# A change to a kernel

A Trainium2 kernel in raw Bass. Each change is traced through the code before it is run; then its result is given, and at the end why.

## The inputs

From the reference program:

~~~python
D_MODEL = 1024
BATCH = 1
SEQ = 512
DEPTH = 1
MEM_LEN = 256
N_HEADS_MLA = 8
QK_NOPE_DIM = 64
QK_ROPE_DIM = 32
QK_HEAD_DIM = QK_NOPE_DIM + QK_ROPE_DIM
V_HEAD_DIM = 64
Q_LORA_RANK = 3 * D_MODEL // 8
KV_LORA_RANK = D_MODEL // 4
MLA_WIDTH = N_HEADS_MLA * V_HEAD_DIM
CONV_WIDTH = D_MODEL // 2
CONV_K = 3
N_HEADS_MEM = 4
MEM_HEAD_DIM = 128
MEM_WIDTH = N_HEADS_MEM * MEM_HEAD_DIM
N_BRANCH = 3
ROPE_BASE = 10000.0
Q_BLOCK = 128
EPS = 1e-6
IN_SIZES = (Q_LORA_RANK, KV_LORA_RANK, QK_ROPE_DIM,
            CONV_WIDTH, CONV_WIDTH, CONV_WIDTH,
            MEM_WIDTH,
            MLA_WIDTH, CONV_WIDTH, MEM_WIDTH,
            N_BRANCH * D_MODEL)
IN_WIDTH = sum(IN_SIZES)
HEAD_DIM = 64
N_FOX_HEADS = 8
N_DIL_HEADS = 8
FOX_WIDTH = N_FOX_HEADS * HEAD_DIM
DIL_WIDTH = N_DIL_HEADS * HEAD_DIM
MIX_WIDTH = FOX_WIDTH + DIL_WIDTH
IN_WIDTH_2 = 3 * FOX_WIDTH + N_FOX_HEADS + 3 * DIL_WIDTH
DILATION_PATTERNS = ((128, 1), (512, 4), (2048, 16))
RMS_EPS = 1e-6
def setup_inputs(seed=0):
    out = dict(first_inputs(seed))
    for name, value in second_inputs(seed + 1).items():
        if name != "x":
            out[name + "_2"] = value
    return out
def setup_inputs(seed=0):
    import zlib
    import numpy as np
    out = dict(_drawn_inputs(seed))
    spreads = {}
    factors = {'q_norm_g': 5.464,
     'kv_norm_g': 4.503,
     'q_head_g': 5.471,
     'k_head_g': 5.435,
     'mem_norm_g': 4.305,
     'mem_q_g': 5.167,
     'mem_k_g': 5.284,
     'conv_b': 3.089,
     'norm1_g_2': 4.041,
     'b_forget_2': 50.408,
     'norm2_g_2': 2.898}
    for name, (base, spread) in spreads.items():
        noise = np.random.default_rng([zlib.crc32(name.encode()), seed]).standard_normal(out[name].shape)
        drawn = base * np.exp(spread * noise) if base else spread * noise
        out[name] = __import__('jax').numpy.asarray(drawn.astype(out[name].dtype))
    for name, factor in factors.items():
        out[name] = (out[name] * factor).astype(out[name].dtype)
    return out
~~~

## The kernel

This version passes the check below. Parts that the changes do not touch are left out, as marked.

~~~python
from contextlib import ExitStack
import numpy as np
import concourse.bass as bass
from concourse import mybir
F32 = mybir.dt.float32
F32R = mybir.dt.float32r
BF16 = mybir.dt.bfloat16
U32 = mybir.dt.uint32
I32 = mybir.dt.int32
ALU = mybir.AluOpType
ACT = mybir.ActivationFunctionType
AX = mybir.AxisListType
P = 128
D = 1024
KD = D // P
T = 512
TB = T // P
MEM = 256
MB = MEM // P
HEADS = 8
QL, KVL = 3, 2
NOPE, ROPE = 64, 32
QKD = NOPE + ROPE
HALF = ROPE // 2
# ... lines 25 to 49 left out
for _name, _k in (("norm", 8), ("qn", 3), ("kvn", 2), ("qh", 1), ("kh", 1), ("cw", 12), ("cb", 4), ("memn", 8),
                  ("mq", 1), ("mk", 1), ("bg", 24), ("norm1", 8), ("norm2", 8), ("bf", 1), ("invf", 1), ("eps", 1)):
    COLS[_name] = _n
    _n += _k
NCOLS = _n
CN = {}
_n = 0
for _name, _k in (("ident", 128), ("negid", 128), ("ones", 128), ("rot", 128), ("iota", 128), ("iota16", 16),
                  ("msf", 128), ("mtf", 128), ("msd", 512), ("mtd", 512), ("cnt", 512)):
    CN[_name] = _n
    _n += _k
NCONST = _n
NKEEP = CN["msf"]
LOADS = []
PROJ = []
STEPS = []
TEMPS = {}
KEPT_R = []
POST_OF = []
def build_schedule():
    if STEPS:
        return
    def load(kind, i, n):
        LOADS.append((kind, i, n))
        return len(LOADS) - 1
    def proj(kind, i, loads, temp=False):
        n = len(PROJ)
        PROJ.append((kind, i, loads))
        if temp:
            TEMPS[n] = len(TEMPS)
            POST_OF.append(None)
        STEPS.append(("proj", n))
        return n
    posts = [0]
    def post(kind, i, ns):
        posts[0] += 1
        for n in ns:
            POST_OF[TEMPS[n]] = posts[0]
        STEPS.append(("post", kind, i, ns, posts[0]))
    def tile(kind, i, k, m, temp=False):
        return proj(kind, i, [load(kind, i, k * m)], temp)
# ... lines 91 to 97 stand in the diff
        n = len(PROJ)
        for k in range(KD - 2):
            part(n, k, k + 1)
            part(n + 1, k, k + 1)
        for i in range(2):
            tile(kind, i, KD, P)
    conv_ns = []
    def conv_part(c):
        conv_ns.append(tile("conv", c, KD, P, True))
        if 2 <= c < 2 + KD:
            STEPS.append(("mem_squares", c - 2))
        if c == 3:
            post("conv", 0, conv_ns[-4:])
        elif c % 4 == 3:
            late.append((c // 4, conv_ns[-4:]))
    late = []
    def late_posts():
        while late:
            post("conv", *late.pop(0))
    for k in range(1, KD - 1):
        STEPS.append(("sum", "x", k))
    STEPS.append(("norm", "x"))
    STEPS.append(("high_h", "x"))
    STEPS.append(("angles",))
    side_by_side("lat")
    for i in range(2, QL + KVL):
        tile("lat", i, KD, P)
    tile("kpe", 0, KD, QKD)
    STEPS.append(("cast",))
    STEPS.append(("rope_tables",))
    STEPS.append(("sq", "kvl"))
    conv_part(0)
    STEPS.append(("norm", "kvl"))
    STEPS.append(("sq", "ql"))
    conv_part(1)
    STEPS.append(("norm", "ql"))
    L = load("uv", 0, KVL * 512)
    for tb in range(TB):
        proj("uv", tb, [L])
    def normed(kind, h):
        pairs = [("qm", i) for i in range(MEM_HEADS)] + [("mk", i) for i in range(MEM_HEADS)]
        n = pairs.index((kind, h)) - 1
        key = {"qm": "mq", "mk": "mk"}[pairs[n][0]] + str(pairs[n][1]) if n >= 0 else None
# ... lines 141 to 171 left out
    def columns(a, kb):
        STEPS.append(("X", a, kb))
        STEPS.append(("L", a, kb))
# ... lines 175 to 282 left out
    for j in range(ATT2):
        a = 12 + j
        for i in range(TB):
# ... lines 286 to 288 left out
            STEPS.append(("L", a, i))
# ... lines 290 to 329 left out
SPLIT = ("lat", "kpe", "conv", "gate", "qm", "r", "br", "wo", "wf", "v2", "qk2", "wo2", "wq")
PHASES = (("x", KD), ("b", 12), ("y", KD), ("x2", KD), ("o", KD), ("h2", KD))
def norm_shape(key):
    if key in ("x", "x2", "h2"):
# ... lines 334 to 336 left out
    if key == "ql":
        return QL, QL * P, T
    if key == "kvl":
        return KVL, KVL * P, T
# ... lines 341 to 344 left out
    return 1, QKD, T
def program(nc, t_in, out):
    build_schedule()
    ctx = ExitStack()
    with ctx:
# ... lines 350 to 359 left out
        blocks = place("blocks", LOW, [SB - LOW], F32)
# ... lines 361 to 393 left out
        NW = 5
        ring = region(o, NW * 1024, NW)
        o += NW * 1024
# ... lines 397 to 427 left out
        lat = region(o, 6 * T, 6)
        o += 6 * T
        km1_off = o
        km1 = region(o, 2 * T, 2)
# ... lines 432 to 436 left out
        memgate = lat[:, 0:4, :]
# ... lines 438 to 498 left out
        bank = [ctx.enter_context(nc.psum_tensor(f"bank{i}", [P, T], F32)) for i in range(8)]
# ... lines 500 to 518 left out
        s_w = [sem(f"weights_in_slot{i}") for i in range(NW)]
        s_proj = sem("projections_done")
        s_evac = sem("projections_evacuated")
        s_post = sem("post_steps_done")
        s_sq = sem("squares_ready")
# ... lines 524 to 528 left out
        s_aux = sem("aux_bank_written")
# ... lines 530 to 594 left out
        s_eo = sem("expert_outputs_done")
        s_eb = sem("output_banks_done")
        s_root = sem("final_roots_done")
        s_ea = sem("expert_outputs_added")
        s_gf = sem("final_gain_loaded")
        s_fin = sem("final_rows_ready")
        s_fsq = sem("final_squares_done")
        s_out = sem("output_stored")
        NORMS = [s[1] for s in STEPS if s[0] == "norm"]
        norm_no = {k: i + 1 for i, k in enumerate(NORMS)}
        sq0, n = {}, 0
        for k in NORMS:
            if k != "mem":
                sq0[k] = n
                n += norm_shape(k)[0]
        sums = {"x": 0, "x2": KD - 2, "h2": 2 * (KD - 2)}
        pi = {(k, i): n for n, (k, i, _) in enumerate(PROJ)}
        evacuated = [not (kind == "v2" and i % 4 < 3) for kind, i, _ in PROJ]
        def ev(n):
            return sum(evacuated[:n + 1])
        auxi, n = {}, 0
        for s in STEPS:
            if s[0] == "norm":
                auxi[("norm", s[1])] = n
                n += 1
            elif s[0] == "rope":
                auxi["rope"] = n
                n += 1
        tiles = [s for s in STEPS if s[0] in ("S", "X")]
        first2 = next(i for i, s in enumerate(tiles) if s[1] >= 12)
        def ring_of(i):
            if i < first2:
                return i - 3, scb[i % 3]
            r = i - first2
            before = i - 5 if r >= 5 else first2 - 1 - (first2 - 1 - r) % 3 if r < 3 else -1
            return before, scb2[r % 5]
        tile_no = {s: i for i, s in enumerate(tiles)}
        tile_bank = {s: ring_of(i)[1] for i, s in enumerate(tiles)}
        tile_before = {s: ring_of(i)[0] for i, s in enumerate(tiles)}
        s_no = {s[1:]: i + 1 for i, s in enumerate(x for x in tiles if x[0] == "S")}
        x_no = {s[1:]: i + 1 for i, s in enumerate(x for x in tiles if x[0] == "X")}
        w_no = {s[1:]: i + 1 for i, s in enumerate(x for x in STEPS if x[0] == "W")}
# ... lines 637 to 643 stand in the diff
        last_use = {}
        for n, (_, _, loads) in enumerate(PROJ):
            for L in loads:
                last_use[L] = n
        kept_count, kept_in = {}, [0] * NE
        for n in KEPT_R:
            kept_in[TEMPS[n] % NE] += 1
            kept_count[n] = kept_in[TEMPS[n] % NE]
        temp_of = {j: n for n, j in TEMPS.items()}
        last_x = max(n for n, p in enumerate(PROJ) if p[0] in ("lat", "kpe", "conv", "gate", "qm", "r"))
        slots, came_before, place_after = {}, {}, {}
        users = {True: [], False: []}
        for n, (kind, i, loads) in enumerate(PROJ):
            if (kind, i) in (("lat", 2), ("wq", 2)):
                slots[n] = 2
                came_before[n] = None if kind == "lat" else n - 3
                place_after[n] = -1 if kind == "lat" else n - 3
            elif kind in SPLIT:
                same = users[kind in ("br", "wf")]
                slots[n] = len(same) % 2
                came_before[n] = same[-2] if len(same) >= 2 else None
                after = came_before[n] if len(same) >= 2 else -1 if kind != "br" else n - 2
                if loads[0] >= NW:
                    was, c, _ = LOADS[loads[0] - NW]
                    by_chunk = was == "mv" and c < 3
                    after = max(after, min(last_use[loads[0] - NW] + (not by_chunk), n - 1))
                place_after[n] = after
                same.append(n)
        UNITS = sorted(place_after, key=lambda n: (place_after[n], n))
        unit = {n: u for u, n in enumerate(UNITS)}
        split_after = {}
        for u, n in enumerate(UNITS):
            split_after.setdefault(place_after[n], []).append(u)
        assert split_after[-1] == [0, 1, 2]
        def flat(u, part):
            n = UNITS[u]
            if PROJ[n][0] in ("br", "wf"):
                return B2[slots[n]][:, part]
            return (U2_third[:, part] if slots[n] == 2 else U2[:, slots[n], part]).rearrange("p k e -> p (k e)")
        H_NO = {"x": 0, "x2": 1, "h2": 2}
        parts0 = {key: sum(n for _, n in PHASES[:i]) for i, (key, _) in enumerate(PHASES)}
        def unit_size(u):
            kind = PROJ[UNITS[u]][0]
            return KD * 8 if kind == "wf" else KD * QKD if kind == "kpe" else 4 * P if kind == "br" else KD * P
        def row_tile(tb, dh):
            return tb if dh == 0 else (tb + 1) % TB + TB
        ROW_BANKS = (2, 7, 3, 4)
        def n_keys(a):
            return MB if HEADS <= a < 12 else TB
        def q0(a, kb):
            return kb * P if a >= 12 else 0
        def at_least(eng, sem, value):
            if not isinstance(value, int) or value > 0:
                eng.wait_ge(sem, value)
        def rounds(eng, n, body, first=False, last=False):
            a, b = int(first), n - int(last)
            if first:
                body(0, False)
            if b > a:
                with eng.Fori(a, b) as it:
                    body(it, False)
            if last:
                body(n - 1, True)
        block = ctx.enter_context(nc.Block())
        @block.sync
        def _(sp):
            for c in range(4):
                sp.dma_start(xT[:, 2 * c:2 * c + 2, :], t_in["xT"][:, 2 * c:2 * c + 2, :]).then_inc(s_x[c], 16)
                if c == 0:
                    sp.dma_start(const, t_in["const"][:, 0:NKEEP]).then_inc(s_const, 16)
                    sp.dma_start(cols, t_in["cols"]).then_inc(s_par, 16)
            def weights(L):
                kind, i, n = LOADS[L]
                if L >= NW:
                    was, c, _ = LOADS[L - NW]
                    if was == "mv" and c < 3:
                        sp.wait_ge(s_chunk, c + 1)
                    else:
                        sp.wait_ge(s_proj, last_use[L - NW] + 1)
                if kind == "uq":
                    w = ring[:, L % NW, 0:n].rearrange("p (k m) -> p k m", m=P)
# ... lines 725 to 730 stand in the diff
                sp.dma_start(gates[4 * c:4 * c + 4].rearrange("i p t -> p i t"),
                             zeros.rearrange("p (i t) -> p i t", i=4)).then_inc(s_zero, 16)
            def keep_r(j):
                n = KEPT_R[j]
                slot = TEMPS[n] % NE
                sp.wait_ge(s_evac, ev(n))
                sp.dma_start(raw_r[j], ebuf[:, slot, :]).then_inc(s_rkept[slot], 16)
            def r_back(j):
                n = KEPT_R[j]
                sp.wait_ge(s_rkept[TEMPS[n] % NE], 16 * kept_count[n])
                if j < NR:
                    sp.wait_ge(s_proj, last_x + 1)
                else:
                    sp.wait_ge(s_post, post_no[("rb", j - NR)])
                sp.dma_start(rgate[:, j % NR, :], raw_r[j]).then_inc(s_rback[j % NR], 16)
            r_load = {L: i for L, (kind, i, _) in enumerate(LOADS) if kind == "r"}
            first_br = next(L for L, (kind, _, _) in enumerate(LOADS) if kind == "br")
            sp.wait_ge(s_zset, 1)
            for L in range(len(LOADS)):
                weights(L)
                if L - NW in r_load:
                    keep_r(r_load[L - NW])
                if 0 <= L - first_br - 2 < 3 * KD:
                    r_back(L - first_br - 2)
                if NW <= L < NW + NKEYS // 4:
                    zero_gates(L - NW)
                if L == NW - 1:
                    sp.dma_start(craw, t_in["const"][:, NKEEP:NCONST]).then_inc(s_raw, 16)
                    sp.dma_start(pos_i[NOPE:QKD, :], t_in["pos"].to_broadcast([ROPE, T])).then_inc(s_pos, 16)
                    sp.dma_start(memT, t_in["memT"]).then_inc(s_mem, 16)
                    sp.wait_ge(s_par, 16)
                    for p0, p1 in ((NOPE, NOPE + HALF), (NOPE + HALF, NOPE)):
                        sp.dma_start(col("bf", 0, p0, p0 + HALF),
                                     t_in["cols"][p1:p1 + HALF, COLS["qh"]:COLS["qh"] + 1],
                                     allow_slow_non_contiguous=True).then_inc(s_swap, 16)
                if LOADS[L][:2] == ("wq", 3):
                    sp.wait_ge(s_proj, pi[("wo2", KD - 1)] + 1)
                    sp.dma_start(sk, t_in["sk"]).then_inc(s_sk, 16)
            def load_u(e, slot):
                at_least(sp, s_ulo, e - 3)
                sp.dma_start(UR[:, slot, :], t_in["uT"][bass.ds(e, 1)].rearrange("s p n -> p (s n)"))\
# ... lines 772 to 778 left out
            def tile(e, slot=None):
                slot = e % 4 if slot is None else slot
                keep(e, slot)
                load_u(e + 4, slot)
            def load_values(m, e, slot):
                at_least(sp, s_vlo, m - 3)
                sp.dma_start(VR[:, slot, :], t_in["v"][bass.ds(e, 1)].rearrange("s p n -> p (s n)"))\
# ... lines 786 to 794 left out
            sp.wait_ge(s_proj, pi[("wo2", KD - 1)] + 1)
# ... lines 796 to 825 left out
            sp.dma_start(gf, t_in["gf"].to_broadcast([P, D])).then_inc(s_gf, 16)
# ... lines 827 to 836 left out
        def _(pool):
# ... lines 838 to 840 left out
            def low_weights(u):
# ... lines 842 to 848 left out
                nc.gpsimd.tensor_tensor(flat(u, 1)[:, 0:n], ring[:, loads[0] % NW, 0:n],
                                        flat(u, 0)[:, 0:n].bitcast(F32), ALU.subtract).then_inc(s_wlo, 1)
            def key_bias(j):
# ... lines 852 to 856 left out
                src = zsm[j:j + 1, 2, :] if j < 8 else t_in["bias"][j - 8:j - 7, :]
                pool.dma_start(K2[NOPE:NOPE + 1, j % 4, :], src).then_inc(s_kb[j % 4], 16)
            def second_block_buffers(lows):
# ... lines 860 to 862 left out
                nc.gpsimd.memset(Q2[NOPE:NOPE + 1, :, :], 1.0).then_inc(s_init2, 1)
# ... lines 864 to 875 left out
            for s in STEPS:
# ... lines 877 to 879 left out
                elif s[0] == "proj":
                    for u in split_after.get(s[1], []):
# ... lines 882 to 922 left out
            v_rows = t_in["v"].rearrange("a b d -> (a b) d")
# ... lines 924 to 937 left out
        def _(pe):
# ... lines 939 to 943 left out
            def proj(n, part=None):
                kind, i, loads = PROJ[n]
                k_begin = begun.get(n, 0)
# ... lines 947 to 949 left out
                if n >= 2 and k_begin == 0:
                    pe.wait_ge(s_evac, ev(n - 2))
# ... lines 952 to 955 left out
                else:
                    for L in loads:
                        pe.wait_ge(s_w[L % NW], arrives[L])
                ps = pj[n % 2]
                w = ring[:, loads[0] % NW, :]
                def run(nk, m, rhs, N=T):
                    for k in range(k_begin, min(k_end, nk)):
                        last = mm(ps[0:m, 0:N], w[:, k * m:(k + 1) * m], rhs(k),
                                  start=(k == 0), stop=(k == nk - 1))
                    return last
                def split(m, nk=KD):
                    u = unit[n]
                    phase = {"lat": "x", "br": "b", "wo": "y", "wf": "x2", "wo2": "o", "wq": "h2"}.get(kind)
                    first = i < 3 if kind == "br" else i == 0
                    x_low = {"br": ol, "wo": yl, "wo2": ol}.get(kind, hl)
                    for k in range(k_begin, min(k_end, nk)):
# ... lines 972 to 975 left out
                        for j, (part, x) in enumerate(((0, high), (0, x_low[:, t, :]), (1, high))):
                            last = mm(ps[0:m, :], flat(u, part)[:, k * m:(k + 1) * m], x,
                                      start=(k == 0 and j == 0), stop=(k == nk - 1 and j == 2))
                    return last
                def values():
                    u = unit[n]
                    c = i % 4
                    if i == 0:
                        pe.wait_ge(s_Ph, x_no[(HEADS + MEM_HEADS - 1, MB - 1)])
                        pe.wait_ge(s_O, O_no[HEADS + MEM_HEADS - 1])
                    for tb in range(TB):
                        if i == 4:
                            if tb < TB - 1:
                                pe.wait_ge(s_vfree, tb + 1)
                            else:
                                pe.wait_ge(s_evac, ev(pi[("v2", 3)]))
                        for k in range(2):
                            t = 2 * c + k
                            if i < 4:
                                pe.wait_ge(s_hl, parts0["x2"] + t + 1)
                            for j, (part, x) in enumerate(((0, hh), (0, hl), (1, hh))):
                                last = mm(bank[3 + tb][:, :], x[:, t, tb * P:(tb + 1) * P],
                                          flat(u, part)[:, k * T:(k + 1) * T],
                                          start=(t == 0 and j == 0), stop=(t == KD - 1 and j == 2))
                        if c == 3 and tb < TB - 1:
                            last.then_inc(s_vb, 1)
                    return last
                def tok(lhs, nk, chunk):
                    for k in range(nk):
                        L = loads[k // chunk]
                        last = mm(ps[:, :], lhs(k), ring[:, L % NW, (k % chunk) * T:(k % chunk + 1) * T],
                                  start=(k == 0), stop=(k == nk - 1))
                        if kind == "mv" and i == MB - 1 and k % chunk == chunk - 1 and k < nk - 1:
                            last.then_inc(s_chunk, 1)
                    return last
                if kind == "v2":
                    last = values()
                elif kind in SPLIT:
                    last = split(8 if kind == "wf" else QKD if kind == "kpe" else P, 4 if kind == "br" else KD)
                elif kind == "uq":
                    pe.wait_ge(s_norm, norm_no["ql"])
# ... lines 1017 to 1023 stand in the diff
                elif kind == "mk":
                    pe.wait_ge(s_norm, norm_no["mem"])
                    last = run(KD, P, lambda k: memT[:, k, :], N=MEM)
                elif kind == "mv":
                    pe.wait_ge(s_norm, norm_no["mem"])
                    last = tok(lambda k: memT[:, k, i * P:(i + 1) * P], KD, 2)
                if not part:
                    last.then_inc(s_proj, 1)
            def sum_squares(key, k):
                nk, width, N = norm_shape(key)
                i, j = auxi[("norm", key)], sq0[key] + k
                if k == 0:
                    need_aux(i)
                rows = min(width, P)
                pe.wait_ge(s_sq, j + 1)
                mm(ax[i % 2][0:rows, 0:N], ones[0:rows, 0:rows], sq[0:rows, j % NQ, 0:N],
                   start=(k == 0), stop=(k == nk - 1)).then_inc(s_squsd if k < nk - 1 else s_aux, 1)
            def rows_transposed(dh, tb, to):
                for k in range(4):
                    last = nc.tensor.transpose(to[:, k * P:(k + 1) * P], xT[:, 4 * dh + k, tb * P:(tb + 1) * P], ident)
                return last
            def norm(key):
                nk = norm_shape(key)[0]
                if key == "mem":
                    i = auxi[("norm", key)]
                    need_aux(i)
                    pe.wait_ge(s_msq, 2 * nk - 1)
                    mm(ax[i % 2][:, 0:MEM], ones, dtmp[:, 0:MEM], start=True, stop=True).then_inc(s_aux, 1)
                    return
                if key in sums:
                    i, j = auxi[("norm", key)], sq0[key] + nk - 1
                    need_aux(i)
                    pe.wait_ge(s_sum, sums[key] + nk - 2)
                    mm(ax[i % 2][:, :], ones, rs, start=True, stop=False)
                    if key == "h2":
                        pe.wait_ge(s_post, post_no[("res2", 3)])
                        pe.wait_ge(s_O, O_no[12 + ATT2 - 1])
                        rows_transposed(0, 0, bank[3]).then_inc(s_hx0, 1)
                    pe.wait_ge(s_sq, j + 1)
                    mm(ax[i % 2][:, :], ones, sq[:, j % NQ, :], start=False, stop=True).then_inc(s_aux, 1)
                    if key == "h2":
# ... lines 1065 to 1069 left out
            def rope():
# ... lines 1071 to 1073 left out
                mm(ax[i % 2][0:QKD, :], rot[0:QKD, 0:QKD], lat[0:QKD, 5, :], start=True, stop=True).then_inc(s_aux, 1)
            def operands(a):
                if a < HEADS:
                    return qm1[:, a % 2, :], km1[:, a % 2, :], QKD
                if a < 12:
                    return mq[:, a - HEADS, :], mkT[:, a - HEADS, :], P
                return Q2[:, (a - 12) % 4, :], K2[:, (a - 12) % 4, :], NOPE + 1
# ... lines 1081 to 1088 left out
            def S(a, qb):
                q, k, K = operands(a)
                if qb == 0:
# ... lines 1092 to 1095 left out
                    else:
# ... lines 1097 to 1099 left out
                        pe.wait_ge(s_evac, ev(pi[("qk2", 2 * p + 1)]))
                        pe.wait_ge(s_kb[(a - 12) % 4], 16 * ((a - 12) // 4 + 1))
                ps = score_bank(("S", a, qb))
                N = (qb + 1) * P if a >= 12 else n_keys(a) * P
                last = mm(ps[:, 0:N], q[0:K, qb * P:(qb + 1) * P], k[0:K, 0:N], start=True, stop=(a < 12))
                if 12 <= a < 20:
                    last = mm(ps[:, qb * P:N], idb, msf, start=False, stop=True)
                elif a >= 20:
                    last = mm(ps[:, 0:N], idb, msd[:, T - N:T], start=False, stop=True)
                last.then_inc(s_S, 1)
            def X(a, kb):
                if kb == 0:
                    pe.wait_ge(s_W, w_no[(a, TB - 1)])
                ps = score_bank(("X", a, kb))
                for qb in range(q0(a, kb) // P, TB):
                    last = nc.tensor.transpose(ps[:, qb * P:(qb + 1) * P], Pb[qb][:, kb * P:(kb + 1) * P], ident)
                last.then_inc(s_X, 1)
            def PV(a, kb):
# ... lines 1118 to 1120 left out
                if kb == 0 and a in (0, HEADS, 12, 20):
                    last_v = {0: ("uv", TB - 1), HEADS: ("mv", MB - 1), 12: ("v2", 3), 20: ("v2", 7)}[a]
                    pe.wait_ge(s_evac, ev(pi[last_v]))
# ... lines 1124 to 1130 left out
            def counts():
                pe.wait_ge(s_raw, 16)
                c = CN["cnt"] - NKEEP
                for m in range(4):
                    last = nc.tensor.transpose(ob[:, (3 - m) * P:(4 - m) * P], craw[:, c + m * P:c + (m + 1) * P],
                                               ident)
                last.then_inc(s_ct, 1)
            pe.wait_ge(s_const, 16)
            for s in STEPS:
# ... lines 1140 to 1155 left out
                elif s[0] == "keys":
# ... lines 1157 to 1162 left out
                    pe.wait_ge(s_evac, ev(pi[("wq", i)]))
# ... lines 1164 to 1167 left out
                    for tb in range(TB):
                        last = mm(bank[3 + i % 4][:, tb * P:(tb + 1) * P], pq[:, i % 4, tb * P:(tb + 1) * P],
                                  sk[:, i, :], start=True, stop=True)
                    last.then_inc(s_qs, 1)
            pe.wait_ge(s_qe, 2 * PEER_HEADS - 2)
            for tb in range(2, TB):
                last = rows_transposed(1, tb, bank[ROW_BANKS[tb]])
            last.then_inc(s_hx, 1)
            pe.wait_ge(s_evac, ev(len(PROJ) - 1))
            def hidden(e, slot):
                pe.wait_ge(s_ulo, e + 1)
                at_least(pe, s_gelu, e - 1)
                for k in range(KD):
                    for w, x in ((0, hh), (0, hl), (1, hh)):
                        last = mm(bank[slot % 2][:, :], U4[:, slot, w, k, :], x[:, k, :],
                                  start=(k == 0 and x is hh and w == 0), stop=(k == KD - 1 and w == 1))
                last.then_inc(s_hid, 1)
# ... lines 1185 to 1214 left out
        def _(act):
# ... lines 1216 to 1231 left out
            def cast():
              act.wait_ge(s_raw, 16)
              act.wait_ge(s_const, 16)
              for dst, name, n in ((msf, "msf", 128), (msd, "msd", 512)):
                c = CN[name] - NKEEP
                nc.scalar.copy(dst, craw[:, c:c + n]).then_inc(s_cast, 1)
              act.wait_ge(s_ct, 1)
              nc.scalar.copy(cnt, ob[:, :]).then_inc(s_cast, 1)
              nc.scalar.copy(idb, ident).then_inc(s_cast, 1)
            def evac(n):
                kind, i, _ = PROJ[n]
                if kind == "v2":
                    if i % 4 == 3:
                        V = (VA, VB)[i // 4]
                        for tb in range(TB):
                            if tb < TB - 1:
                                act.wait_ge(s_vb, (TB - 1) * (i // 4) + tb + 1)
                            else:
                                act.wait_ge(s_proj, n + 1)
                            nc.scalar.copy(V[:, tb], bank[3 + tb][:, :].rearrange("p (h d) -> p h d", h=HEADS))\
                                .then_inc(s_vfree if tb < TB - 1 else s_evac, 1)
                    return
                act.wait_ge(s_proj, n + 1)
                ps = pj[n % 2]
                if n in TEMPS:
                    j = TEMPS[n]
                    dst = ebuf[:, j % NE, :]
                    if j >= NE and temp_of[j - NE] in kept_count:
                        act.wait_ge(s_rkept[j % NE], 16 * kept_count[temp_of[j - NE]])
                    elif j >= NE:
                        act.wait_ge(s_post, POST_OF[j - NE])
                    if kind == "conv" and i == 0:
                        act.wait_ge(s_tab, 1)
                    if kind == "gate" or (kind == "conv" and i % 4 == 3):
                        A(dst, ps[:, :], ACT.Silu).then_inc(s_evac, 1)
                    elif kind == "wf":
                        A(dst[0:8, :], ps[0:8, :], ACT.Identity, bias=col("bf", 0, 0, 8)).then_inc(s_evac, 1)
                    else:
                        nc.scalar.copy(dst, ps[:, :]).then_inc(s_evac, 1)
                elif kind == "lat":
                    nc.scalar.copy(lat[:, i, :], ps[:, :]).then_inc(s_evac, 1)
                elif kind == "kpe":
                    nc.scalar.copy(lat[0:QKD, 5, :], ps[0:QKD, :]).then_inc(s_rc, 1)
                    chain[0] += 1
                    act.wait_ge(s_rc, chain[0])
# ... lines 1277 to 1290 stand in the diff
                elif kind == "gate":
                    A(memgate[:, i - 4, :], ps[:, :], ACT.Silu).then_inc(s_evac, 1)
                elif kind == "qm":
                    nc.scalar.copy(mq[:, i, :], ps[:, :]).then_inc(s_evac, 1)
                elif kind == "mk":
                    nc.scalar.copy(mkT[:, i, :], ps[:, 0:MEM]).then_inc(s_evac, 1)
                elif kind == "mv":
                    nc.scalar.copy(mv[:, i, :], ps[:, :]).then_inc(s_evac, 1)
                elif kind == "qk2":
                    p, s = i // 2, i % 2
                    if i == 0:
                        act.wait_ge(s_init2, 1)
                    dst = (Q2, K2)[s]
                    scale = (DH ** -0.5, 1.0)[s]
                    for u in range(2):
                        ins = A(dst[0:DH, (2 * p + u) % 4, :], ps[u * DH:(u + 1) * DH, :], ACT.Copy, scale=scale)
                    ins.then_inc(s_evac, 1)
                else:
                    assert kind == "wq"
                    if i >= 4:
                        act.wait_ge(s_qs, i - 3)
                    nc.scalar.copy(pq[:, i % 4, :], ps[:, :]).then_inc(s_evac, 1)
            def high_weights(u):
                kind, _, loads = PROJ[UNITS[u]]
                n = unit_size(u)
                L = loads[0]
                act.wait_ge(s_w[L % NW], arrives[L])
                if came_before[UNITS[u]] is not None:
                    act.wait_ge(s_proj, came_before[UNITS[u]] + 1)
                nc.scalar.copy(flat(u, 0)[:, 0:n], ring[:, L % NW, 0:n]).then_inc(s_whi, 1)
            def square_summed(j):
                key = max((k for k in sq0 if sq0[k] <= j), key=lambda k: sq0[k])
                if j == sq0[key] + norm_shape(key)[0] - 1:
                    act.wait_ge(s_aux, auxi[("norm", key)] + 1)
                elif key in sums:
                    act.wait_ge(s_sum, sums[key] + max(j - sq0[key], 1))
                else:
                    used = [min(norm_shape(k)[0] - 1, j + 1 - sq0[k]) for k in sq0 if k not in sums and sq0[k] <= j]
                    act.wait_ge(s_squsd, sum(used))
            def squares(key, parts=None):
                nk, width, N = norm_shape(key)
                rows = min(width, P)
                for k in parts or range(nk):
                    j = sq0[key] + k
                    if key == "x":
                        act.wait_ge(s_x[k // 2], 16)
                        src = xT[:, k, :]
                    elif key == "x2":
                        act.wait_ge(s_post, post_no[("res", k)])
                        src = xT[:, k, :]
                    elif key == "h2":
                        act.wait_ge(s_post, post_no[("res2", k)])
                        src = xT[:, k, :]
                    elif key == "ql":
                        act.wait_ge(s_evac, ev(pi[("lat", k)]))
                        src = lat[:, k, :]
                    elif key == "kvl":
                        act.wait_ge(s_evac, ev(pi[("lat", QL + k)]))
                        src = lat[:, QL + k, :]
                    elif key.startswith("mq"):
                        act.wait_ge(s_evac, ev(pi[("qm", int(key[2:]))]))
                        src = mq[:, int(key[2:]), :]
                    elif key.startswith("mk"):
                        act.wait_ge(s_evac, ev(pi[("mk", int(key[2:]))]))
# ... lines 1355 to 1361 stand in the diff
                    A(sq[0:rows, j % NQ, 0:N], src, ACT.Square, scale=width ** -0.5).then_inc(s_sq, 1)
            def norm(key):
                nk, width, N = norm_shape(key)
                rows = min(width, P)
                if ("sq", key) not in STEPS and key not in ("x2", "h2", "mem"):
                    squares(key)
                if key == "x":
                    high_weights(0)
                    high_weights(1)
                elif key == "h2":
                    high_weights(waiting.pop(0))
                i, j = auxi[("norm", key)], norm_no[key]
                ln_exp_table()
                act.wait_ge(s_aux, i + 1)
                if j > 1:
                    act.wait_ge(s_norm, j - 1)
                r = rs[0:rows, 0:N]
                if key == "x":
                    act.wait_ge(s_par, 16)
                A(r, ax[i % 2][0:rows, 0:N], ACT.Ln, bias=col("eps", 0, 0, rows),
                  scale=1.0 / width if key == "mem" else 1.0).then_inc(s_auxfree[i % 2], 1)
                act.wait_ge(s_auxfree[i % 2], i // 2 + 1)
                A(r, r, ACT.Exp, scale=-0.5).then_inc(s_rs, 1)
            def rope_tables():
                act.wait_ge(s_cos, 1)
                A(sinT[NOPE:QKD, :], rtmp[NOPE:QKD, :], ACT.Sin).then_inc(s_tab, 1)
                act.wait_ge(s_cos, 2)
                A(cosT[NOPE:QKD, :], cosT[NOPE:QKD, :], ACT.Sin).then_inc(s_tab, 1)
            def E(a, qb):
                scores = tile_bank[("S", a, qb)]
                act.wait_ge(s_max, s_no[(a, qb)])
                if a > 0:
                    done = n_keys(a - 1) - 1
                    act.wait_ge(s_X, x_no[(a - 1, min(qb, done) if a > 12 else done)])
                N, c = (qb + 1) * P if a >= 12 else n_keys(a) * P, 4 * (a % 2) + qb
                if a < 20:
                    A(Pb[qb][:, 0:N], scores[:, 0:N], ACT.Exp, bias=nmx[:, c:c + 1],
                      accum_out=rsum[:, c:c + 1]).then_inc(s_E, 1)
                else:
                    A(Pb[qb][:, 0:N], scores[:, 0:N], ACT.Exp, bias=nmx[:, c:c + 1]).then_inc(s_E, 1)
            def high_probs(a, kb):
# ... lines 1403 to 1407 left out
                nc.scalar.copy(PT[:, (x - 1) % 4, c0:T], tile_bank[("X", a, kb)][:, c0:T]).then_inc(s_Ph, 1)
# ... lines 1409 to 1417 left out
            for s in STEPS:
                if s[0] == "proj":
                    evac(s[1])
                    waiting += split_after.get(s[1], [])
                    if PROJ[s[1]][0] != "qk2" or PROJ[s[1]][1] < 4:
                        while waiting and waiting[0] != unit[pi[("wq", 2)]]:
# ... lines 1424 to 1449 left out
                elif s[0] == "split":
                    for k in range(s[2], s[3]):
                        if s[1] == "b":
# ... lines 1453 to 1455 left out
                            nc.scalar.copy(oh[k // 8][:, k % 8, :], oT[:, k, :]).then_inc(s_hh, 1)
# ... lines 1457 to 1460 left out
                        else:
                            act.wait_ge(s_O, O_no[12 + 2 * k + 1])
                            act.wait_ge(s_proj, pi[("qk2", ATT2 - 1)] + 1)
                        nc.scalar.copy(hh[:, k, :], (yT if s[1] == "y" else oT)[:, k, :]).then_inc(s_hh, 1)
                elif s[0] == "high_h":
                    for k in range(KD):
# ... lines 1467 to 1470 left out
                        nc.scalar.copy(hh[:, k, :], hT[:, k, :]).then_inc(s_hh, 1)
                        if s[1] == "h2" and k >= TB:
                            act.wait_ge(s_hx0, TB)
                            nc.scalar.copy(xT[:, k - TB, :], bank[3 + k - TB][:, :]).then_inc(s_hxc, 1)
                    if s[1] == "x":
                        high_weights(2)
                elif s[0] == "keys":
# ... lines 1478 to 1481 left out
                    nc.scalar.copy(sc[:, i, :], bank[3 + i % 4][:, :]).then_inc(s_qe, 1)
            def high_u(e, slot):
                act.wait_ge(s_u[slot], (e - slot) * 4 + 16)
                at_least(act, s_hid, e - 3)
                nc.scalar.copy(U4[:, slot, 0].rearrange("p k e -> p (k e)"), UR[:, slot, :]).then_inc(s_uhi, 1)
# ... lines 1487 to 1501 left out
            for tb in range(TB):
                nc.scalar.copy(xT[:, row_tile(tb, 1), :], bank[ROW_BANKS[tb]][:, :]).then_inc(s_hxc, 1)
# ... lines 1504 to 1512 left out
            def high_v(j, it, slot):
                act.wait_ge(s_v[slot], it * 16 + 16)
                at_least(act, s_eo, j - 3)
                nc.scalar.copy(V2[slot // 2][:, slot % 2, 0], VR[:, slot, :]).then_inc(s_vhi, 1)
            def high_a(j, slot):
                act.wait_ge(s_act, j + 1)
                nc.scalar.copy(A2[:, slot, 0], AF[:, slot, 0:TD]).then_inc(s_ahi, 1)
# ... lines 1520 to 1559 left out
        def _(dve):
# ... lines 1561 to 1575 left out
            link(V.tensor_scalar(col("qh", 0, 0, QKD), col("qh", 0, 0, QKD), QKD ** -0.5, None, ALU.mult))
            link(V.tensor_scalar(col("mq"), col("mq"), P ** -0.5, None, ALU.mult))
            def norm(key):
# ... lines 1579 to 1583 left out
                for k in range(nk):
# ... lines 1585 to 1588 left out
                    elif key == "ql":
                        dst = src = lat[:, k, :]
                        g = col("qn", k)
                    elif key == "kvl":
                        dst = src = lat[:, QL + k, :]
# ... lines 1594 to 1603 left out
                    elif key[0] == "q":
                        q = qm1[:, int(key[1:]) % 2, :]
                        dve.wait_ge(s_turn, int(key[1:]) + 1)
                        V.tensor_tensor(q[NOPE:QKD, :], q[NOPE:QKD, :], rs[NOPE:QKD, :], ALU.mult)
                        dst = src = q[0:NOPE, :]
                        g, r = col("qh", 0, 0, NOPE), rs[0:NOPE, :]
                    else:
                        k_ = km1[:, int(key[1:]) % 2, :]
                        V.tensor_tensor(k_[NOPE:QKD, :], lat[NOPE:QKD, 5, :], rs[NOPE:QKD, :], ALU.mult)
                        dst = src = k_[0:NOPE, :]
                        g, r = col("kh", 0, 0, NOPE), rs[0:NOPE, :]
# ... lines 1615 to 1640 left out
            def angles():
                R = slice(NOPE, QKD)
# ... lines 1643 to 1646 left out
                c2 = float(np.float32(np.floor((2 * np.pi - c1) * 2 ** 21) / 2 ** 21))
                c3 = float(2 * np.pi - c1 - c2)
                link(V.tensor_copy(ang, pos_i[R, :]))
                link(V.tensor_scalar(ang, ang, col("invf", 0, NOPE, QKD), None, ALU.mult))
                for which, dst in ((0, t1), (1, t2)):
                    if which:
                        link(V.tensor_scalar(kk, ang, 1.0 / (2 * np.pi), 0.25, ALU.mult, ALU.add))
                    else:
                        link(V.tensor_scalar(kk, ang, 1.0 / (2 * np.pi), None, ALU.mult))
# ... lines 1656 to 1660 left out
                    if which:
                        link(V.tensor_scalar(dst, dst, np.pi / 2, None, ALU.add))
                    V.tensor_scalar(dst, dst, 3.1415925, -3.1415925, ALU.min, ALU.max).then_inc(s_cos, 1)
            def rope():
                i = auxi["rope"]
                R = slice(NOPE, QKD)
                x = lat[R, 5, :]
                dve.wait_ge(s_swap, 32)
                half, both = col("bf", 0, NOPE, NOPE + HALF), col("bf", 0, NOPE, QKD)
                link(V.tensor_scalar(half, half, -1.0, None, ALU.mult))
                link(V.tensor_scalar(both, both, QKD ** -0.5, None, ALU.mult))
                dve.wait_ge(s_evac, ev(pi[("kpe", 0)]))
                V.tensor_scalar(x, x, col("kh", 0, NOPE, QKD), None, ALU.mult).then_inc(s_kpe, 1)
# ... lines 1674 to 1678 left out
                link(V.tensor_scalar(cosT[R, :], cosT[R, :], col("qh", 0, NOPE, QKD), None, ALU.mult))
                link(V.tensor_scalar(sinT[R, :], sinT[R, :], col("bf", 0, NOPE, QKD), None, ALU.mult))
# ... lines 1681 to 1683 left out
            def turn(h):
                R = slice(NOPE, QKD)
                x = qm1[R, h % 2, :]
                dve.wait_ge(s_evac, ev(pi[("uq", h)]))
# ... lines 1688 to 1691 left out
            def S(a, qb):
                dve.wait_ge(s_S, s_no[(a, qb)])
                N = (qb + 1) * P if a >= 12 else n_keys(a) * P
                c = 4 * (a % 2) + qb
                V.tensor_reduce(nmx[:, c:c + 1], tile_bank[("S", a, qb)][:, 0:N], AX.X, ALU.max, negate=True).then_inc(s_max, 1)
            def normalise(a, qb):
                dve.wait_ge(s_E, s_no[(a, qb)])
                N = (qb + 1) * P if a >= 12 else n_keys(a) * P
# ... lines 1700 to 1714 left out
            def post(kind, i, ns):
                for n in ns:
                    dve.wait_ge(s_evac, ev(n))
# ... lines 1718 to 1734 left out
                elif kind == "mgate":
                    dve.wait_ge(s_O, HEADS + MEM_HEADS)
                    dve.wait_ge(s_evac, ev(pi[("gate", 7)]))
# ... lines 1738 to 1874 left out
            def query_lows(h, place):
                for i in QUERY_LOWS.get((h, place), ()):
                    n = pi[("wq", i)]
# ... lines 1878 to 1880 left out
                    V.tensor_tensor(flat(u, 1), ring[:, PROJ[n][2][0] % NW, :], flat(u, 0).bitcast(F32), ALU.subtract)\
# ... lines 1882 to 1969 left out
def _tiles(np_, w, cols_per_tile):
    K, F = w.shape
    t = w.reshape(K // 128, 128, F // cols_per_tile, cols_per_tile).transpose(2, 1, 0, 3)
    return np_.ascontiguousarray(t).reshape(F // cols_per_tile, 128, -1)
def _rows(np_, w, per):
    K, F = w.shape
# ... lines 1976 to 1983 left out
def _constants(np_):
# ... lines 1985 to 1988 left out
    for i in range(HALF):
        rot[NOPE + HALF + i, NOPE + i] = -1.0
        rot[NOPE + i, NOPE + HALF + i] = 1.0
# ... lines 1992 to 2003 left out
def kernel(**inputs):
# ... lines 2005 to 2011 left out
    part = {k: w[:, at[i]:at[i + 1]] for i, k in enumerate(
        ("ql", "kvl", "kpe", "cb", "cc", "cu", "qm", "ga", "gc", "gm", "r"))}
    tl = lambda x, c=128: _tiles(_np, x, c)
    cv = _np.stack([tl(part[k]) for k in ("cc", "cu", "cb", "gc")], axis=1).reshape(16, 128, -1)
    kpe = _np.concatenate([_np.zeros((1024, 64), w.dtype), part["kpe"]], axis=1)
# ... lines 2017 to 2033 left out
        _np.full((128, 1), EPS, _np.float32)], axis=1)
    slopes = 2.0 ** -_np.arange(1, 9, dtype=_np.float32)
    arrays = {
# ... lines 2037 to 2040 left out
        "lat": tl(_np.concatenate([part["ql"], part["kvl"]], axis=1)), "kpe": tl(kpe, 96),
        "conv": cv, "gate": _np.concatenate([tl(part["ga"]), tl(part["gm"])]), "qm": tl(part["qm"]),
        "uq": tl(a["w_uq"][0], 96), "uk": tl(ukv[:, :, :64].reshape(256, 512), 64),
# ... lines 2044 to 2054 left out
    feed, t_in = {}, {}
    for name, x in arrays.items():
        x = _np.ascontiguousarray(x)
        feed[f"in_{name}"] = x
        t_in[name] = nc.dram_tensor(f"in_{name}", x.shape, _mybir.dt.from_np(x.dtype), kind="ExternalInput").ap()
    out = nc.dram_tensor("out_0", (512, 1024), _mybir.dt.float32, kind="ExternalOutput").ap()
    program(nc, t_in, out)
    res = _run(nc, [feed], core_ids=[0])
    return res.results[0]["out_0"].reshape(1, 512, 1024)
~~~

## The check

Each version is built for the chip and then run in the instruction-level simulator with its race detector on. The run must end, and the outputs must be finite and agree with the reference within bounds. A version can fail by a data race, a semaphore race, a deadlock, NaN or inf, wrong values, a read of memory that it has not written, or a refusal by the build. The simulator fills memory that was never written with NaN and refuses most reads of bytes that still belong to an earlier tile.

## Change 1, to the kernel above

~~~diff
--- before.py
+++ after.py
@@ -91,7 +91,8 @@
     def pre_q(h):
         tile("uq", h, QL, P)
     def pre_k(h):
-        tile("uk", h, KVL, NOPE)
+        if h % 2 == 0:
+            tile("uk", h // 2, KVL, P)
     def part(n, k0, k1):
         STEPS.append(("part", n, k0, k1))
     def side_by_side(kind):
@@ -637,7 +638,7 @@
         pv_no = {s[1:]: i + 1 for i, s in enumerate(x for x in STEPS if x[0] == "PV")}
         arrives, n = [], [0] * NW
         for L, (kind, _, _) in enumerate(LOADS):
-            n[L % NW] += 48 if kind == "uq" else 16
+            n[L % NW] += {"uq": 48, "uk": 32}.get(kind, 16)
             arrives.append(n[L % NW])
         O_no = {s[1]: i + 1 for i, s in enumerate(x for x in STEPS if x[0] == "O")}
         post_no = {s[1:3]: s[4] for s in STEPS if s[0] == "post"}
@@ -725,6 +726,12 @@
                     rows = t_in[kind][i].rearrange("p (k m) -> p k m", m=QKD)
                     for m0, m1, c in ((0, 0, QKD), (QKD, NOPE + HALF, HALF), (QKD + HALF, NOPE, HALF)):
                         sp.dma_start(w[:, :, m0:m0 + c], rows[:, :, m1:m1 + c]).then_inc(s_w[L % NW], 16)
+                    return
+                if kind == "uk":
+                    w = ring[:, L % NW, 0:n].rearrange("p (k u m) -> p k u m", k=KVL, u=2)
+                    for u in range(2):
+                        sp.dma_start(w[:, :, u, :], t_in[kind][2 * i + u].rearrange("p (k m) -> p k m", m=NOPE))\
+                            .then_inc(s_w[L % NW], 16)
                     return
                 sp.dma_start(ring[:, L % NW, 0:n], t_in[kind][i]).then_inc(s_w[L % NW], 16)
             def zero_gates(c):
@@ -1017,7 +1024,7 @@
                     last = run(QL, P, lambda k: lat[:, k, :])
                 elif kind == "uk":
                     pe.wait_ge(s_norm, norm_no["kvl"])
-                    last = run(KVL, NOPE, lambda k: lat[:, QL + k, :])
+                    last = run(KVL, P, lambda k: lat[:, QL + k, :])
                 elif kind == "uv":
                     pe.wait_ge(s_norm, norm_no["kvl"])
                     last = tok(lambda k: lat[:, QL + k, i * P:(i + 1) * P], KVL, KVL)
@@ -1277,14 +1284,15 @@
                     nc.scalar.copy(lat[0:ROPE, 5, :], ps[NOPE:QKD, :]).then_inc(s_evac, 1)
                 elif kind == "uq":
                     nc.scalar.copy(qm1[0:QKD, i % 2, :], ps[0:QKD, :])
+                    if i == 0:
+                        act.wait_ge(s_evac, ev(pi[("kpe", 0)]))
+                    nc.scalar.copy(km1[NOPE:QKD, i % 2, :], lat[0:ROPE, 5, :])
                     if i:
                         act.wait_ge(s_turn, i)
                     nc.scalar.copy(rtmp[NOPE:QKD, :], ps[QKD:P, :]).then_inc(s_evac, 1)
-                    if i == 0:
-                        act.wait_ge(s_evac, ev(pi[("kpe", 0)]))
-                    nc.scalar.copy(km1[NOPE:QKD, i % 2, :], lat[0:ROPE, 5, :])
                 elif kind == "uk":
-                    nc.scalar.copy(km1[0:NOPE, i % 2, :], ps[0:NOPE, :]).then_inc(s_evac, 1)
+                    nc.scalar.copy(km1[0:NOPE, 0, :], ps[0:NOPE, :])
+                    nc.scalar.copy(km1[0:NOPE, 1, :], ps[NOPE:P, :]).then_inc(s_evac, 1)
                 elif kind == "uv":
                     src = ps[:, :].rearrange("p (h d) -> p h d", h=HEADS)
                     nc.scalar.copy(VA[:, i], src).then_inc(s_evac, 1)
@@ -1355,7 +1363,7 @@
                         src = mkT[:, int(key[2:]), :]
                     else:
                         h = int(key[1:])
-                        act.wait_ge(s_evac, ev(pi[("u" + key[0], h)]))
+                        act.wait_ge(s_evac, ev(pi[("uq", h) if key[0] == "q" or h % 2 else ("uk", h // 2)]))
                         src = (qm1 if key[0] == "q" else km1)[0:QKD, h % 2, :]
                     if j >= NQ:
                         square_summed(j - NQ)
~~~

### Trace

1. The hunks, in order.
   - `pre_k` issues one "uk" tile of KVL x P for each even head, so 4 projections and 4 loads replace 8 and 8.
   - `arrives` adds 32 per "uk" load on `s_w`.
   - `weights` loads "uk" by two DMAs into one ring slot.
   - The PE runs "uk" with m = P, writing `pj[n % 2]` over 128 partitions.
   - The "uq" evacuation copies the rope rows of `km1` before the `s_turn` wait and before the `s_evac` increment.
   - The "uk" evacuation writes both slots of `km1`, rows 0 to 63.
   - `squares` for an odd key head waits on "uq" h. For an even one it waits on "uk" h//2.

2. Load layout. For i = 0, n = KVL * P = 256 and `w` is p, k = 2, u = 2, m = 64. Half u = 0 of k = 0 fills columns 0..63 and half u = 1 fills 64..127. For k = 1 the halves fill 128..191 and 192..255. The sources are `t_in["uk"][0]` and `[1]`, each 2 * 64 = 128 columns wide. For i = 3 the sources are 6 and 7, the last of the 512/64 = 8 tiles. The matmul takes `w[:, k * m:(k + 1) * m]` with m = 128, which is 0..127 and then 128..255. PSUM rows 0..63 are therefore head 2i and rows 64..127 are head 2i+1. Both DMA shapes are 128 x 2 x 64, so neither the values nor the bounds go wrong here.

3. Could the `s_w` wait pass with half of the tile missing? Each DMA gives 16, the two give 32, and `n[L % NW] += {"uq": 48, "uk": 32}.get(kind, 16)` counts 32. The Trainium skill's page "DMA: Bandwidth & Descriptors" warns that an intermediate count does not tell which bytes have landed. The PE waits for `arrives[L]`, the full total of everything issued on that slot so far. The next load of the slot waits on `s_proj` of the previous user, which itself followed the full count, so no later increment can fill this one in.

4. Does dropping four loads and four projections upset an index? `pj[n % 2]`, `L % NW`, `last_use`, `pi`, `ev` and `place_after` are all computed from the lists. After the heads, n has moved by 4, so the bank parity there is as before. Within the heads the parity changes, but the PE takes `pe.wait_ge(s_evac, ev(n - 2))` and the evacuation takes the same `pj[n % 2]`. `split_after[-1] == [0, 1, 2]` depends on the early loads only: lat 0, 1 and 2. The clamp `min(..., n - 1)` keeps each unit's placement before its use. `zero_gates` counts L from 5 and `r_back` counts from `first_br`. The printed code hard-codes no ring slot for a later load. No circular wait appears.

5. Operands of the new evacuation. `nc.scalar.copy(km1[0:NOPE, 1, :], ps[NOPE:P, :])` reads 64 partitions from 64 and writes 64 from 0. It is a ScalarE read of PSUM and a write to SBUF. Moving across partitions is already done by `lat[0:ROPE, 5, :]` from `ps[NOPE:QKD, :]`, and both starts are multiples of 32 and 64. The first of the two copies carries no increment. ScalarE is strict FIFO, and the second copy's increment follows it, as with the two-part `qk2` evacuation, where `ins.then_inc` is on the last only. The bank is thus released after both reads.

6. Is the rope half of `km1` there when the odd head is squared? For h = 1, `squares("k1")` reads `km1[0:QKD, 1, :]`. Rows 0..63 come from "uk" 0. Rows 64..95 come from the "uq" 1 evacuation. "uk" 0 finished long before "uq" 1, so a wait on "uk" 0 does not itself cover the rope copy. The changed line waits on `("uq", h)` for odd h. The copy now stands before the `rtmp` copy that increments `s_evac`, so reaching ev("uq", 1) covers it. Because `s_evac` counts upward, that value also covers "uk" 0, as long as `pre_k(0)` comes before `pre_q(1)`. For h = 0 the wait on "uk" 0 covers "uq" 0 if the query tile comes first. Heads 2 and 7 repeat the two cases.

7. Does the moved rope copy lose a guard? It used to follow `act.wait_ge(s_turn, i)`. For i = 2 it writes rows 64..95 of slot 0, whose last readers are the S matmuls of head 0 and whose last DVE writer is `norm` of k0. The `qm1[0:QKD, 0]` copy just before it needs the same retirement of head 0, and it too stands ahead of `s_turn`. `act.wait_ge(s_proj, n + 1)` gives it: PE matmuls complete in program order, S of head 0 precedes "uq" 2, and S followed its norms. `s_turn` protects `rtmp`, and that write still follows the wait. For i = 0 the wait for "kpe" moved along with the copy, and the copy reads `lat[0:ROPE, 5]`, which `rope` does not write (it uses `lat[R, 5]`, rows 64..95).

8. The larger question is slot 1 at an even head. "uk" 1, issued at h = 2, overwrites `km1[0:NOPE, 1]`, which holds head 1's keys. Formerly only slot 0, head 0's, was written there. The evacuation waits on `s_proj`, so it is safe exactly when S(1, 0..3) stand before "uk" 1 in the PE stream. In that case the DVE's writes to slot 1 are also over, since S(1, .) follows norm k1. If `pre_k(2)` stands between S(1, 0) and S(1, 3), the write would be unordered with a read. The head loop that places them is left out (175 to 282), so this is not decided by a printed line.

9. Indirect signs. The old `km1` had two slots, which would permit projecting head h+1 during S of head h but does not show that it happens. `pre_k` keeps its call at odd heads as an empty call, so the placement was left alone. The reordered rope copy and the changed wait in `squares` treat precisely the hazards that pairing creates. Computing the next head's projections after a head's scores, while its softmax runs, is the natural filling for the PE, and in that order step 8 is covered by `s_proj`.

10. Early use of slot 1. The first write to slot 1 now comes at "uk" 0, one head sooner. `km1` has its own `region(o, 2 * T, 2)`. An earlier tenant in left-out lines cannot be excluded. Slot 1's rope rows are not read before "uq" 1 writes them. At the end, "uk" 3 writes heads 6 and 7 and no later "uk" follows.

11. Weighing. Layout, counts, bank release and the odd head's squares hold on the printed lines. The riskiest new access is the write of `km1[0:NOPE, 1, :]` at an even head against S of the preceding odd head. `act.wait_ge(s_proj, n + 1)` closes it, provided those scores were issued earlier. If they were not, the failure would be a data race on `km1`. The forecast is a pass, with that race as the main doubt.

Verdict before the run: it passes the check (chance of passing: 66 in 100).

### Result

The version passed the check. It also gave the right result on a Trainium2 chip.

## Why change 1 passed

A near version failed with a data race:

~~~text
RaceCondition: Single-core race (core 0)
READ(blocks) without proper synchronization with prior op WRITE(blocks) which is Activation instruction #86, but this READ is only synchronized with Activation instructions through #85.
Prior Instruction I-9144 : ACT TensorCopy out=[dt.float32@blocks_set+2659840:[[40960, 32], [1, 512]]] in=[dt.float32@blocks_set+37376:[[40960, 32], [1, 512]]] 
Current Instruction I-9154 : ACT Activation wait:S[aux_bank_written]>=5 out=[dt.float32@blocks_set+8192:[[40960, 96], [1, 512]]] in=[dt.float32@blocks_set+38400:[[40960, 96], [1, 512]], 0, 0.10206207261596575, 0] func=ActivationFunctionType.Square  update:S[squares_ready]++1
~~~

From that version to this one:

~~~diff
--- before.py
+++ after.py
@@ -1285,10 +1285,10 @@
                 elif kind == "uq":
                     nc.scalar.copy(qm1[0:QKD, i % 2, :], ps[0:QKD, :])
+                    if i == 0:
+                        act.wait_ge(s_evac, ev(pi[("kpe", 0)]))
+                    nc.scalar.copy(km1[NOPE:QKD, i % 2, :], lat[0:ROPE, 5, :])
                     if i:
                         act.wait_ge(s_turn, i)
                     nc.scalar.copy(rtmp[NOPE:QKD, :], ps[QKD:P, :]).then_inc(s_evac, 1)
-                    if i == 0:
-                        act.wait_ge(s_evac, ev(pi[("kpe", 0)]))
-                    nc.scalar.copy(km1[NOPE:QKD, i % 2, :], lat[0:ROPE, 5, :])
                 elif kind == "uk":
                     nc.scalar.copy(km1[0:NOPE, 0, :], ps[0:NOPE, :])
@@ -1364,5 +1364,5 @@
                     else:
                         h = int(key[1:])
-                        act.wait_ge(s_evac, ev(pi[("uq", h) if key[0] == "q" else ("uk", h // 2)]))
+                        act.wait_ge(s_evac, ev(pi[("uq", h) if key[0] == "q" or h % 2 else ("uk", h // 2)]))
                         src = (qm1 if key[0] == "q" else km1)[0:QKD, h % 2, :]
                     if j >= NQ:
~~~

The pairing takes away a cover. Before, every key head had its own "uk" evacuation, queued after the "uq" evacuation that wrote the rope rows of `km1`, and `squares` waited on it. Now "uk" 0 serves head 1 as well and finishes before "uq" 1 writes rows 64 to 95 of slot 1.

The near version shows the gap. Its prior write starts at 2659840 = 64 * 40960 + 38400, with 32 partitions. It reads offset 37376, which is `lat[0:ROPE, 5, :]`. Offset 38400 is two tiles of 512 further on, `km1` slot 1. The reader is the 96-partition Square with scale 96 ** -0.5, so it is key head 1.

There the rope copy stood after the copy carrying `.then_inc(s_evac, 1)`. It was Activation instruction #86, while the reader was ordered only through #85, likely the `rtmp` copy.

This version puts the rope copy ahead of that increment. `act.wait_ge(s_evac, ev(pi[("uq", h) if key[0] == "q" or h % 2 else ("uk", h // 2)]))` then waits for it at odd key heads. Which of the two edits alone would suffice is not run.

The rule comes from the message: queue order on Activation does not order its own read after its own write. The Trainium skill's VectorE page states the same hazard, with a ScalarE case.

The trace in hindsight. The forecast was right. Step 6 decided it: it saw that a wait on "uk" does not itself cover the rope copy, and that the copy now precedes the `s_evac` increment. In the near version the copy stood after that increment, and that was its fault. Step 11 ranked another access first, the write of `km1[0:NOPE, 1, :]` against the scores of the preceding odd head. Steps 8 and 9 rested on the left-out head loop, step 9 by guessing from the edit's intent. Step 6 assumed the same loop's order, step 7's retirement of head 0 did too, and step 10 left an earlier tenant of the region open. The simulator pass settles these doubts for the checker. On the chip only the right result is reported, which does not prove the order.

To carry over. When one projection comes to serve two heads, look for data whose readiness was implied by the removed per-head evacuation, such as the odd head's rope rows. Check that its write precedes a semaphore increment the reader waits for, even on the same engine.
